# A change to a kernel

A Trainium2 kernel in Tile. Each change is traced through the code before it is run; then its result is given, and at the end why.

## The inputs

From the reference program:

~~~python
D_MODEL = 1024
BATCH = 1
SEQ = 1024
DEPTH = 2
DEC_BATCH = 1
DEC_SEQ = 64
PAST_LEN = 128
CHUNK = 64
N_EVEN = (DEPTH + 1) // 2
N_ODD = DEPTH // 2
A_WIDTH = D_MODEL // 2
A_HEAD_DIM = 64
A_HEADS = A_WIDTH // A_HEAD_DIM
A_DECAY_LORA = 64
A_ICL_LORA = 64
A_GATE_LORA = 128
A_PROJ = 3 * A_WIDTH + A_DECAY_LORA + A_ICL_LORA + A_GATE_LORA
A_NORM_EPS = 64e-5
B_VWIDTH = D_MODEL // 2
B_KWIDTH = B_VWIDTH // 2
B_HEADS = 4
B_KEY_DIM = B_KWIDTH // B_HEADS
B_VAL_DIM = B_VWIDTH // B_HEADS
B_GATE_LORA = 16
B_GATE_NORM = 16.0
B_PROJ = 2 * B_KWIDTH + 2 * B_VWIDTH + B_GATE_LORA
MIX_PROJ = A_PROJ + B_PROJ
C_HEAD_DIM = 64
C_HEADS = D_MODEL // C_HEAD_DIM
C_PAST_CHUNKS = 8
C_PAST_ROWS = C_PAST_CHUNKS * CHUNK
C_BAND = C_PAST_ROWS + CHUNK
C_REL_CLIP = 128
FFN_HIDDEN = ((8 * D_MODEL + 3 * 256 - 1) // (3 * 256)) * 256
LN_EPS = 1e-5
DEEPNORM_ALPHA = (2.0 * DEPTH) ** 0.25
DEEPNORM_BETA = (8.0 * DEPTH) ** -0.25
NEG_INF = -1e30
F32 = jnp.float32
~~~

The reference program's inputs, by name, type and shape:

~~~text
x_prompt: float32 [1, 1024, 1024]
x_sample: float32 [1, 64, 1024]
state_a_wkv: float32 [1, 1, 8, 64, 64]
state_a_shift: float32 [1, 1, 1792]
state_b_gla: float32 [1, 1, 4, 64, 128]
cache_c_k: float32 [1, 1, 16, 128, 64]
cache_c_v: float32 [1, 1, 16, 128, 64]
w_in_mix: float32 [1, 1024, 3344]
a_mu: float32 [1, 1792]
a_w0: float32 [1, 512]
a_w2: float32 [1, 64, 512]
a_a0: float32 [1, 512]
a_a2: float32 [1, 64, 512]
a_g2: float32 [1, 128, 512]
a_k_k: float32 [1, 512]
a_k_a: float32 [1, 512]
a_r_k: float32 [1, 8, 64]
a_ln_w: float32 [1, 512]
a_ln_b: float32 [1, 512]
b_alpha_up: float32 [1, 16, 256]
b_alpha_bias: float32 [1, 256]
b_norm_w: float32 [1, 128]
w_out_mix: float32 [1, 1024, 1024]
c_w_qkv: float32 [1, 1024, 3072]
c_rel_bias: float32 [1, 16, 257]
c_w_o: float32 [1, 1024, 1024]
ln1_w: float32 [2, 1024]
ln1_b: float32 [2, 1024]
ln2_w: float32 [2, 1024]
ln2_b: float32 [2, 1024]
ffn_w_in: float32 [2, 1024, 5632]
ffn_w_out: float32 [2, 2816, 1024]
~~~

## The kernel

This version passes the check below. Parts that the changes do not touch are left out, as marked.

~~~python
from contextlib import ExitStack
from types import SimpleNamespace
import numpy as np
import concourse.bass as bass
import concourse.tile as tile
from concourse import mybir
F32 = mybir.dt.float32
F32R = mybir.dt.float32r
U8 = mybir.dt.uint8
AF = mybir.ActivationFunctionType
ALU = mybir.AluOpType
PS = bass.MemoryType.PSUM
DR = bass.MemoryType.DRAM
D = 1024
# ... lines 15 to 68 left out
class Kern:
# ... lines 70 to 76 left out
    def load_w(self, src, shape):
        nc = self.nc
        raw = self.wp.tile(shape, F32, tag="wr", name="wr", bufs=2)
        self.last_w = nc.sync.dma_start(raw, src).ins
        hi = self.wp.tile(shape, F32R, tag="wh", name="wh", bufs=self.WB)
        lo = self.wp.tile(shape, F32R, tag="wl", name="wl", bufs=self.WB)
# ... lines 83 to 104 left out
    def gemm_ts(self, ps, ws, hi, lo, kts, cols):
        n = len(kts)
        for i, kt in enumerate(kts):
# ... lines 108 to 110 left out
            self.T.matmul(ps, xh, wl, start=False, stop=(lo is None and i == n - 1))
            if lo is not None:
# ... lines 113 to 122 left out
    def setup(self):
        nc, tc, ctx = self.nc, self.tc, self.ctx
        self.WB = 4
# ... lines 126 to 130 left out
        self.wp = ctx.enter_context(tc.tile_pool(name="wp", bufs=2))
# ... lines 132 to 148 left out
        self.NSL, self.slot = 4, 0
# ... lines 150 to 170 left out
    def load_xt(self, hf, src=None, kts=range(8), cols=None, pool=None):
        x, cs = self.xt[hf], cols or slice(0, self.N[hf])
        n = cs.stop - cs.start
        for kt in kts:
            raw = pool.tile([128, n], F32, tag="yr", name="yraw", bufs=8) if pool else self.wp.tile([128, n], F32, tag="wr", name="xraw", bufs=2)
            self.nc.sync.dma_start(raw, self.a[f"xt{hf}"][:, kt, cs] if src is None else src[kt, :, cs])
# ... lines 177 to 242 left out
    def inproj_rwkv(self, hf, pool, w0={}):
        nc, V, A, G, T = self.nc, self.V, self.A, self.G, self.T
        n, c0 = self.N[hf], self.base[hf]
        for ct in (4, 5, 6, 7, 12, 13, 0, 8, 1, 9, 2, 10, 3, 11):
# ... lines 247 to 250 left out
            if ct < 12:
                which, p = ct // 4, ct % 4
                nc.sync.dma_start(self.rkv_d[which, p, :, c0 : c0 + n], xs)
                if which == 1:
# ... lines 255 to 267 left out
            elif ct == 12:
# ... lines 269 to 453 left out
    def rw2(self, sp, u):
# ... lines 455 to 472 left out
        t0 = sp.tile([128, n, 128], F32, tag="t0", name="t0", bufs=1)
# ... lines 474 to 479 left out
        nc.sync.dma_start(t0, self.mats(self.t_d[sl], n))
        u.btt = sp.tile([128, n, 2, 64], F32, tag="btt", name="btt", bufs=3)
        ttt = u.btt[:, :, 0, :]
        for h in range(2):
            A.copy(ttt[QH[h]], t0[QH[h], :, QH[h]])
# ... lines 485 to 491 left out
        for l in range(2):
# ... lines 493 to 496 left out
            if l == 0:
                A.copy(ys, pY)
                for c in range(n):
                    T.matmul(pZ[:, c, :], t0[:, c, :], ys[:, c, :], start=True, stop=True)
# ... lines 501 to 506 left out
    def state(self, sp, p, src=None):
        s = sp.tile([64, 2, 64], F32, tag=f"S{p}", name="S", bufs=2)
        if src is None:
# ... lines 510 to 516 left out
        def st(tag, w, bufs=2, rows=128):
# ... lines 518 to 538 left out
        bs, mv, rstd = st("bs", 12)[:W], st("mv", 4)[:W], st("rstd", 2)[:W]
        u.on = on = st("on", 128)[:W]
# ... lines 541 to 556 left out
        py = self.sbank("py")
# ... lines 558 to 563 left out
    def rwkv(self, hf, sp, n, src, S):
# ... lines 565 to 574 left out
        def three(i):
# ... lines 576 to 580 left out
            elif hf == 0 and c0 == PA - 64 * n:
# ... lines 582 to 655 left out
            y = sp.tile([128, 2, 64], F32, tag="gy", name="gy", bufs=2)
            V.scalar_tensor_tensor(y, ps[:, 256:384].rearrange("p (h s) -> p h s", h=2), self.gnwh, sg[:, :, cs],
                                   op0=ALU.mult, op1=ALU.mult)
            nc.sync.dma_start(self.yg_d[4 + 2 * p : 6 + 2 * p, :, y0 + 64 * c : y0 + 64 * c + 64].rearrange("k p t -> p k t"), y)
        return S
    def gla(self, hf, sp, n, S):
        nc = self.nc
        def tile(p):
            return sp.tile([128, 128], F32, tag=f"gS{p}", name="gS", bufs=2)
        if S is None:
            S = [None, None]
            for p in range(2):
                s = tile(p)
                nc.sync.dma_start(s, self.a["gla0"][p])
                s = self.gla_unit(sp, p, 1, self.base[0] + SMP, s, SMP)
                nc.sync.dma_start(self.a["s_gla"][p], s)
                S[p] = tile(p)
                self.G.memset(S[p], 0.0)
                yield
        for c in range(0, (PA, NB)[hf] // 64, n):
            for p in range(2):
                S[p] = self.gla_unit(sp, p, n, self.base[hf] + 64 * c, S[p], 64 * c)
                yield
        if hf == 0:
            for p in range(2):
                nc.sync.dma_start(self.gla_d[p], S[p])
    def toks(self, hf):
        n = self.N[hf]
        t = [(i, 128 * i, min(128, n - 128 * i)) for i in range((n + 127) // 128)]
        return [t[i] for i in (2, 0, 3, 1, 4)] if self.paired and hf else t
    def load_acc(self, hf, src, pool):
        acc = {}
        for i, t0, m in self.toks(hf):
            acc[i] = pool.tile([128, D], F32, tag="acc", name="acc", bufs=len(self.toks(hf)))
            self.nc.sync.dma_start(acc[i][:m], src[self.base[hf] + t0 : self.base[hf] + t0 + m, :])
        return acc
    def tsg(self, hf, acc, wsrc, pairs, hi, lo, first, after=None, packed=None, between=None):
        def load(nh):
            ws = []
            for pr in pairs:
                h_, l_ = self.load_w(wsrc(nh, pr), [128, 2, 512])
                ws += [(h_[:, j, :], l_[:, j, :]) for j in range(2)]
            return ws
        kts = [2 * pr + j for pr in pairs for j in range(2)]
        def part(ws, nh, i, t0, m):
            two = packed and m == 64
            ps = self.bank()
            if two:
                self.gemm_ts(ps, ws, packed, None, kts, lambda x: x[:, 0:128])
            else:
                self.gemm_ts(ps[:m], ws, hi, lo, kts, lambda x: x[:, t0 : t0 + m])
            a = acc[i][:m, 512 * nh : 512 * nh + 512]
            if first:
                self.V.scalar_tensor_tensor(a, a, ALPHA, ps[:m], op0=ALU.mult, op1=ALU.add)
            else:
                self.V.tensor_tensor(a, a, ps[:m], op=ALU.add)
            if two:
                self.V.tensor_tensor(a, a, ps[m:], op=ALU.add)
        if after is None or between:
            for nh in range(2):
                ws = load(nh)
                for i, t0, m in self.toks(hf):
                    part(ws, nh, i, t0, m)
                    if after and nh:
                        if between is not True:
                            between()
                        after(i)
        else:
            ws = [load(nh) for nh in range(2)]
            for i, t0, m in self.toks(hf):
                for nh in range(2):
                    part(ws[nh], nh, i, t0, m)
                after(i)
    def pack(self, pool):
        xt = self.xt[0]
        xs = pool.tile([128, 8, 128], F32R, tag="xpk", name="xpk", bufs=1)
        self.A.copy(xs[:, :, 0:64], xt.hi[:, :, SMP:])
        self.G.tensor_copy(xs[:, :, 64:128], xt.lo[:, :, SMP:])
        return lambda kt: xs[:, kt, :]
    def proj(self, hf, acc, wname, after, pool=None, between=None):
        xt = self.xt[hf]
# ... lines 737 to 743 stand in the diff
            self.nc.sync.dma_start(gb[:, j, :], bass.AP(tensor=src.tensor, offset=src.offset + layer * D, ap=[[0, 128], [1, D]]))
        V, A, G, T = self.V, self.A, self.G, self.T
        xt = self.xt[hf]
        def tile(i):
            t0 = 128 * i
            m = min(128, self.N[hf] - t0)
            a = acc[i][:m]
            halves = []
            bs = self.ap.tile([128, 2, 6], F32, tag="bs", name="bs", bufs=2)[:m]
            for j in range(2):
                V.bn_stats(bs[:, j, :], a[:, 512 * j : 512 * j + 512])
            mv = self.ap.tile([128, 2], F32, tag="mv", name="mv", bufs=2)[:m]
            V.bn_aggr(mv, bs)
            rstd = self.ap.tile([128, 1], F32, tag="rstd", name="rstd", bufs=2)[:m]
            G.tensor_scalar(rstd, mv[:, 1:2], 1.0, 1e-5, op0=ALU.mult, op1=ALU.add)
            G.tensor_tensor(rstd, rstd, self.mhalf[:m], op=ALU.pow)
            for j in range(2):
                c = slice(512 * j, 512 * j + 512)
                V.scalar_tensor_tensor(a[:, c], a[:, c], mv[:, 0:1], gb[:m, 0, c], op0=ALU.subtract, op1=ALU.mult)
                if j == 0:
                    A.mul(a[:, c], a[:, c], rstd)
                    G.tensor_tensor(a[:, c], a[:, c], gb[:m, 1, c], op=ALU.add)
                else:
                    V.scalar_tensor_tensor(a[:, c], a[:, c], rstd, gb[:m, 1, c], op0=ALU.mult, op1=ALU.add)
                if transpose:
                    ps = self.tpsum()
                    for k in range(4):
                        kt = 4 * j + k
                        T.transpose(ps[:, m * k : m * k + m], a[:, 128 * kt : 128 * kt + 128], self.ident[:m, :m])
                    p3 = ps[:, : 4 * m].rearrange("p (k t) -> p k t", k=4)
                    ks, ts = slice(4 * j, 4 * j + 4), slice(t0, t0 + m)
                    if sums is None:
                        self.split(xt.hi[:, ks, ts], xt.lo[:, ks, ts], p3)
                    else:
# ... lines 778 to 784 stand in the diff
    def ffn(self, hf, layer, acc, hp, after, last=None):
        n, xt, V, A = self.N[hf], self.xt[hf], self.V, self.A
        hs = {}
        done = 0
        for j in range(NHT):
            wg = self.load_w(self.a["w_fi"][layer, j], [128, 8, 128])
            wu = self.load_w(self.a["w_fi"][layer, NHT + j], [128, 8, 128])
            sg = self.banks(hf)
            self.gemm_ws(wg, xt, sg)
            t = hp.tile([128, n], F32, tag="ht", name="ht", bufs=2)
            for ps, c0, w in sg:
                A.activation(t[:, c0 : c0 + w], ps, AF.Tanh, scale=0.5)
                V.scalar_tensor_tensor(t[:, c0 : c0 + w], t[:, c0 : c0 + w], 1.0, ps, op0=ALU.add, op1=ALU.mult)
            su = self.banks(hf)
            self.gemm_ws(wu, xt, su)
            for ps, c0, w in su:
                V.scalar_tensor_tensor(t[:, c0 : c0 + w], t[:, c0 : c0 + w], 0.5, ps, op0=ALU.mult, op1=ALU.mult)
            hh = hp.tile([128, SMP + 128 if hf == 0 else n], F32R, tag="hh", name="hh", bufs=self.HB)
            hl = hp.tile([128, SMP if hf == 0 else n], F32R, tag="hl", name="hl", bufs=self.HB)
            A.copy(hh[:, :n], t)
            m = hl.shape[1]
            V.tensor_tensor(hl, t[:, :m], hh[:, :m].bitcast(F32), op=ALU.subtract)
            if hf == 0:
                V.tensor_tensor(hh[:, n : n + 64], t[:, m:n], hh[:, m:n].bitcast(F32), op=ALU.subtract)
            hs[j] = (hh, hl)
            end = j + 1
            if end in self.GROUPS:
                self.tsg(hf, acc, lambda nh, pr: self.a["w_fo"][layer, nh, pr], range(done // 2, end // 2),
                         lambda kt: hs[kt][0], lambda kt: hs[kt][1], done == 0, after() if end == NHT else None,
                         (lambda kt: hs[kt][0][:, SMP : SMP + 128]) if hf == 0 else None, last)
                for i in range(done, end):
                    del hs[i]
                done = end
            yield j
    def s_operands(self, pool, tmp):
        V, A = self.V, self.A
        hi, lo = self.xt[1].hi, self.xt[1].lo
        H = slice(0, 320), slice(320, 640)
        K = slice(0, 4), slice(4, 8)
        x = {"A11": [(t[:, K[0], H[0]]) for t in (hi, lo)], "A12": [(t[:, K[1], H[0]]) for t in (hi, lo)],
             "A22": [(t[:, K[1], H[1]]) for t in (hi, lo)], "S1": [(t[:, K[0], H[1]]) for t in (hi, lo)]}
        for n in ("S2", "S3", "S4"):
            x[n] = [pool.tile([128, 4, 320], F32R, name=n + p, tag=n + p) for p in "hl"]
        held = set()
        def put(n, cs, src, eng=None):
            self.split(x[n][0][:, :, cs], x[n][1][:, :, cs], src, eng)
        def chunk(q, p):
            cs = slice(64 * (q % 5), 64 * (q % 5) + 64)
            own, other = (("A11", "A12"), ("S1", "A22"))[:: 1 if q < 5 else -1]
            here = (q + 5) % 10 in held
            for n, src in zip(own, p):
                if n != "S1" or not here:
                    put(n, cs, src)
            if not here:
                held.add(q)
                return
            def tmp_(n):
                return tmp.tile([128, 4, 64], F32, tag=n, name=n, bufs=1)
            def back(n, t):
                V.tensor_tensor(t, x[n][0][:, :, cs].bitcast(F32), x[n][1][:, :, cs].bitcast(F32), op=ALU.add)
                return t
            c, s, t = tmp_("sc"), tmp_("ss"), tmp_("st")
            u, v = tmp_("su"), s
            if q < 5:
                a11, a12 = p
                back("S1", c)
                V.tensor_tensor(s, c, back("A22", t), op=ALU.add)
            else:
                a11, a12 = back("A11", t), None
                A.copy(c, p[0])
                V.tensor_tensor(s, p[1], c, op=ALU.add)
            put("S1", cs, s, self.G)
            V.tensor_tensor(c, a11, c, op=ALU.subtract)
            put("S3", cs, c, self.G)
            V.tensor_tensor(u, s, a11, op=ALU.subtract)
            put("S2", cs, u, self.G)
            V.tensor_tensor(v, a12 or back("A12", t), u, op=ALU.subtract)
            put("S4", cs, v, self.G)
        def sums(i, p1, p2):
            for e in range(2):
                chunk(2 * i + e, [p[:, :, 64 * e : 64 * e + 64] for p in (p1, p2)])
        return x, sums
    def s_weights(self, j, layer, turn):
        V, A, G, nc = self.V, self.A, self.G, self.nc
# ... lines 869 to 875 stand in the diff
            hi, lo = turn("wh", F32R)[:, :m], turn("wl", F32R)[:, :m]
            A.copy(hi, src)
            V.tensor_tensor(lo, src, hi.bitcast(F32), op=ALU.subtract)
            for i, n in enumerate(names):
                B[n] = hi[:, 4 * i : 4 * i + 4], lo[:, 4 * i : 4 * i + 4]
        put(("B11", "B21"), g)
        G.tensor_tensor(g[:, b1], u[:, b1], g[:, b1], op=ALU.subtract)
        G.tensor_tensor(u[:, b1], u[:, b2], u[:, b1], op=ALU.subtract)
        put(("B22",), u[:, b2])
        G.tensor_tensor(u[:, b2], u[:, b2], g[:, b1], op=ALU.subtract)
        put(("T3", "T2"), u)
# ... lines 887 to 897 stand in the diff
                for kt in range(4):
                    T.matmul(ps, wh[:, kt, :], xh[:, kt, :], start=(first and kt == 0), stop=False, skip_group_check=True)
                    T.matmul(ps, wh[:, kt, :], xl[:, kt, :], start=False, stop=False, skip_group_check=True)
                    T.matmul(ps, wl[:, kt, :], xh[:, kt, :], start=False, stop=(kt == 3), skip_group_check=True)
            def tmp(n, w=320):
                return hp.tile([128, w], F32, tag=n, name=n, bufs=2)
            t = tmp("ht", 640)
            t1, t2 = t[:, :320], t[:, 320:]
            c1, c2, c3 = tmp("c1"), tmp("c2"), tmp("c3")
            product(pa, "A11", "B11", True)
            A.copy(c1, pa)
            product(pc, "S1", "T1", True)
            product(pb, "S2", "T2", True)
            V.tensor_tensor(c1, pb, c1, op=ALU.add)
            V.tensor_tensor(c2, pc, c1, op=ALU.add)
            product(pd, "S3", "T3", True)
            V.tensor_tensor(c3, pd, c2, op=ALU.add)
            product(pe, "S4", "B22", True)
            V.tensor_tensor(c2, pe, c2, op=ALU.add)
            product(pa, "A12", "B21", False)
            A.activation(t1, pa, AF.Tanh, scale=0.5)
            V.scalar_tensor_tensor(t1, t1, 1.0, pa, op0=ALU.add, op1=ALU.mult)
            G.tensor_tensor(t1, t1, c2, op=ALU.mult)
            product(pd, "A22", "T4", False)
            V.tensor_tensor(c1, pd, c1, op=ALU.add)
            A.activation(t2, c1, AF.Tanh, scale=0.5)
            V.scalar_tensor_tensor(t2, t2, 1.0, c1, op0=ALU.add, op1=ALU.mult)
            G.tensor_tensor(t2, t2, c3, op=ALU.mult)
            hh, hl = hidden(j)
            A.activation(hh, t, AF.Copy, scale=0.5)
            V.scalar_tensor_tensor(hl, t, 0.5, hh.bitcast(F32), op0=ALU.mult, op1=ALU.subtract)
            hs[j] = hh, hl
            end = j + 1
            if end in self.GROUPS:
                self.tsg(1, acc, lambda nh, pr: self.a["w_fo"][layer, nh, pr], range(done // 2, end // 2),
                         lambda kt: hs[kt][0], lambda kt: hs[kt][1], done == 0, after() if end == NHT else None)
                for i in range(done, end):
                    del hs[i]
                done = end
    def bias_setup(self, pool):
        nc = self.nc
        r = pool.tile([128, NA], F32, tag="ht", name="r", bufs=2)[0:16, 0:384]
        nc.sync.dma_start(r[:, 127:384], self.a["rel_flip"])
        self.V.tensor_copy(r[:, 0:127], r[:, 127:128].to_broadcast([16, 127]))
        nc.sync.dma_start(self.brow_d, r)
    def bias_copies(self, h):
        self.nc.sync.dma_start(self.bias_d[h], self.brow_d[h : h + 1, :].to_broadcast([128, 384]))
    def cache_setup(self, pool):
        nc, T = self.nc, self.T
        for q in range(4):
            cv = pool.tile([128, 4, 64], F32, tag="ck", name="cv", bufs=1)
            nc.sync.dma_start(cv, self.a["ck_v"][4 * q : 4 * q + 4].rearrange("h t d -> t h d"))
            hl = pool.tile([128, 4, 2, 64], F32R, tag="ckh", name="cvh", bufs=1)
            self.split(hl[:, :, 0, :], hl[:, :, 1, :], cv)
            nc.sync.dma_start(self.vd[1024:1152, 512 * q : 512 * q + 512], hl.rearrange("t h l d -> t (h l d)").bitcast(F32))
        for q in range(2):
            ck = pool.tile([128, 8, 64], F32, tag="ck", name="ck", bufs=1)
            nc.sync.dma_start(ck, self.a["ck_k"][8 * q : 8 * q + 8].rearrange("h t d -> t h d"))
            ps = self.tpsum()
            for k in range(4):
                T.transpose(ps[:, 128 * k : 128 * k + 128], ck[:, 2 * k : 2 * k + 2, :].rearrange("t h d -> t (h d)"), self.ident)
            hi = pool.tile([128, 512], F32R, tag="ckh", name="ckh", bufs=1)
            lo = pool.tile([128, 512], F32R, tag="ckl", name="ckl", bufs=1)
# ... lines 961 to 966 left out
    def qk(self, hf, hp, pool, bufs):
        nc, V, A, T, n, xt = self.nc, self.V, self.A, self.T, self.N[hf], self.xt[hf]
        c0 = self.base[hf]
        for ct in (hp, 8 + hp):
# ... lines 971 to 993 left out
            if hf == 0:
# ... lines 995 to 997 left out
                nc.sync.dma_start(self.a["s_k"][2 * hp : 2 * hp + 2].rearrange("h t d -> t h d"),
                                  kt.rearrange("t (h d) -> t h d", h=2))
            else:
# ... lines 1001 to 1004 left out
                for h in range(2):
                    nc.sync.dma_start(self.a["p_k"][2 * hp + h].rearrange("(j t) d -> t j d", j=4), kt[:, :, h, :])
    def vproj(self, hf, pool, bufs):
        nc, A, V, xt = self.nc, self.A, self.V, self.xt[hf]
        packed = self.pack(pool) if hf == 0 else None
        for nh in range(2):
# ... lines 1011 to 1014 left out
            for i, t0, m in self.toks(hf):
# ... lines 1016 to 1021 left out
                else:
                    self.gemm_ts(ps, ws, xt.h, xt.l, list(range(8)), lambda x: x[:, t0 : t0 + m])
                    f = None
                if hf == 1:
                    r0 = PA + t0
                    dst = self.a["p_v"][8 * nh : 8 * nh + 8, r0 - 512 : r0 - 512 + m, :] if r0 >= 512 else None
                elif t0 == SMP:
                    r0 = 1152
                    dst = self.a["s_v"][8 * nh : 8 * nh + 8]
                else:
                    r0, dst = t0, None
                hl = pool.tile([128, 8, 2, 64], F32R, tag="vh", name="vh", bufs=bufs)
                self.split(hl[:m, :, 0, :], hl[:m, :, 1, :], (ps if f is None else f)[:m].rearrange("t (h d) -> t h d", h=8))
                nc.sync.dma_start(self.vd[r0 : r0 + m, 1024 * nh : 1024 * nh + 1024], hl[:m].rearrange("t h l d -> t (h l d)").bitcast(F32))
                if dst is not None:
                    if f is None:
# ... lines 1038 to 1040 left out
    def attention(self, hf, hp, sp, parts=None):
# ... lines 1042 to 1049 left out
        vs = slice(256 * hp, 256 * hp + 256)
# ... lines 1051 to 1057 left out
        tiles = []
        for q in range((PA, NB)[hf] // 128):
            qt = q + kt0 * hf
            tiles.append((128 * q, 128, [(k, 128 * k, 128) for k in range(max(0, qt - 4), qt + 1)]))
        groups = [tiles[:3], tiles[3:]] if hf else [tiles, [(SMP, 64, [(kt0, PA, 128), (kt0 + 1, PA + 128, 64)])]]
        for h in range(2):
            rows = slice(128 * hp + 64 * h, 128 * hp + 64 * h + 64)
# ... lines 1065 to 1075 left out
            bd = self.bias_d[2 * hp + h]
# ... lines 1077 to 1081 left out
            for grp in groups:
                ng, first = len(grp), grp[0][2][0][0]
                if parts is None:
                    ph, pl = (sp.tile([128, 9, 128], F32R, tag=t, name=t, bufs=self.PB) for t in ("ph", "pl"))
                else:
                    ph, pl = parts[self.turn % len(parts)]
                    self.turn += 1
# ... lines 1089 to 1091 left out
                    b0 = bw - nk if m == 128 else bw - 256
                    qc = slice(q0, q0 + m)
                    np_ = 2 if nk > 512 else 1
                    w = nk // np_
                    sps = self.at_ps.tile([128, 2, 512], F32, tag="s", name="sps", bufs=1)
                    for pz in range(np_):
                        kc = slice(k0 + w * pz, k0 + w * pz + w)
                        T.matmul(sps[:m, pz, :w], qs[:, 0, qc], ks[:, kc], start=True, stop=False)
                        T.matmul(sps[:m, pz, :w], qs[:, 1, qc], ks[:, kc], start=False, stop=True)
                    s = sp.tile([128, bw], F32, tag="s", name="s", bufs=self.QB)
                    mx = sp.tile([128, 4], F32, tag="mx", name="mx", bufs=2)
                    V.tensor_tensor_reduce(
                        s[:m, :nk].rearrange("p (z w) -> p z w", z=np_), sps[:m, :np_, :w],
                        bias[:m, b0 : b0 + nk].rearrange("p (z w) -> p z w", z=np_), 1.0, NEG * 3,
                        op0=ALU.add, op1=ALU.max, accum_out=mx[:m, 0:1])
                    V.tensor_scalar(mx[:m, 1:2], mx[:m, 0:1], -1.0, None, op0=ALU.mult)
                    A.activation(s[:m, :nk], s[:m, :nk], AF.Exp, bias=mx[:m, 1:2], accum_out=mx[:m, 2:3])
                    V.reciprocal(mx[:m, 3:4], mx[:m, 2:3])
                    G.tensor_scalar(s[:m, :nk], s[:m, :nk], mx[:m, 3:4], None, op0=ALU.mult)
                    for j0 in range(0, len(keys), 4):
                        js = keys[j0 : j0 + 4]
                        tp = self.at_ps.tile([128, 512], F32, tag="t", name="tp", bufs=3)
                        for j, (k, _, kk) in enumerate(js):
                            T.transpose(tp[:kk, 128 * j : 128 * j + m], s[:m, 128 * (j0 + j) : 128 * (j0 + j) + kk], self.ident[:m, :m])
                        cnt = len(js)
                        a0 = (js[0][0] - first) * ng + i
                        if m == 128:
                            ops = [(slice(a0, a0 + (cnt - 1) * ng + 1, ng), slice(0, cnt), 128)]
                        else:
                            ops = [(slice(j, j + 1), slice(j, j + 1), kk) for j, (k, _, kk) in enumerate(js)]
                        for dst, src, kk in ops:
                            t3 = tp[:kk].rearrange("p (j q) -> p j q", q=128)[:, src, :m]
                            hi = ph[:kk, dst, :m]
                            A.copy(hi, t3)
                            V.tensor_tensor(pl[:kk, dst, :m], t3, hi.bitcast(F32), op=ALU.subtract)
                op = self.at_ps.tile([128, 512], F32, tag="t", name="op", bufs=3)
                cover = {}
                for i, (q0, m, keys) in enumerate(grp):
                    for k, _, kk in keys:
                        cover.setdefault(k, []).append((i, m, kk))
                order = sorted(cover, key=lambda k: -len(cover[k]))
                for x, k in enumerate(order):
                    i0, (i1, m, kk) = cover[k][0][0], cover[k][-1]
                    a0 = (k - first) * ng
                    wv = vt[:kk, k, h, :]
                    oo = op[:, 128 * i0 : 128 * i1 + m]
                    for l, p in enumerate((ph, pl)):
                        pp = p[:kk, a0 + i0 : a0 + i1 + 1, :m]
                        T.matmul(oo, wv, pp, start=(x + l == 0), stop=(x + l == len(order)))
                q0 = grp[0][0]
                q1 = grp[-1][0] + grp[-1][1]
                t = sp.tile([64, 384], F32, tag="ot", name="ot", bufs=1)
                A.copy(t[:, : q1 - q0], op[64:128, : q1 - q0])
                V.tensor_tensor(o[64 * h : 64 * h + 64, q0:q1], op[0:64, : q1 - q0], t[:, : q1 - q0], op=ALU.add)
        if hf == 0:
            self.split(xt.h(hp), xt.l(hp), o)
        else:
            nc.scalar.dma_start(self.og_d[hp], o)
    def run(self):
        nc, tc, a = self.nc, self.tc, self.a
        self.setup()
        self.wkv_d = self.dp.tile([4, 128, 64], F32, name="wkv_d", tag="wkv_d")
# ... lines 1154 to 1160 stand in the diff
        mc = es_scan.enter_context(tc.tile_pool(name="mc", bufs=1, side="right"))
        es_yr = ExitStack()
        yp = es_yr.enter_context(tc.tile_pool(name="yr", bufs=1))
        w0 = {4: self.load_w(a["w_in"][4], [128, 8, 128])}
        self.load_xt(0, pool=yp)
        for ct in (5, 6):
            w0[ct] = self.load_w(a["w_in"][ct], [128, 8, 128])
        one = es_one.enter_context(tc.tile_pool(name="one", bufs=1))
        self.mixer_consts(mc, one)
        self.inproj_rwkv(0, one, w0)
        sc = es_scan.enter_context(tc.tile_pool(name="sc", bufs=1, side="right"))
        self.IF = 4
        r = self.rwkv(0, sc, 2, None, [])
        for _ in range(4):
            next(r)
        self.inproj_gla(0, one)
        g = self.gla(0, sc, 1, None)
        for _ in r:
            next(g, None)
        for _ in g:
            pass
        self.xt[1] = self.xt_tiles_in(es_one.enter_context(tc.tile_pool(name="xb", bufs=1, side="right")), 8 - NA * 8 // NB)
        self.load_xt(1)
        self.inproj_gla(1, one)
        self.inproj_rwkv(1, one)
        nc.sync.dma_start(a["s_shift"].rearrange("c p -> p c"), self.shS)
        nc.sync.dma_start(a["p_shift"].rearrange("c p -> p c"), self.shP)
        es_one.close()
        self.load_xt(0, self.yg_d, (4, 5, 6, 7, 0, 1, 2, 3), pool=yp)
        es_yr.close()
        self.ap = self.ctx.enter_context(tc.tile_pool(name="ap", bufs=1))
        es_a = ExitStack()
        pa = es_a.enter_context(tc.tile_pool(name="accA", bufs=1))
        acc0 = self.load_acc(0, a["x"], pa)
        xd = lambda hf: (lambda t0, m: self.x_d[self.base[hf] + t0 : self.base[hf] + t0 + m, :])
        gS = []
        for p in range(2):
            s = sc.tile([128, 128], F32, tag=f"gS{p}", name="gS", bufs=2)
            nc.sync.dma_start(s, self.gla_d[p])
            gS.append(s)
        S = []
        g = self.gla(1, sc, 1, gS)
        r = self.rwkv(1, sc, 2, self.wkv_d, S)
        for _ in range(self.PRE):
            next(r)
            next(g)
        self.proj(0, acc0, "w_om", self.layer_norm(0, acc0, "ln1", 0), pa)
        for _ in r:
            next(g, None)
        for _ in g:
            pass
        hp = es_a.enter_context(tc.tile_pool(name="hpA", bufs=1))
        for j in self.ffn(0, 0, acc0, hp, lambda: self.layer_norm(0, acc0, "ln2", 0, xd(0))):
            if j == 6:
                self.bias_setup(hp)
            if 12 <= j < 20:
                for h in range(2 * j - 24, 2 * j - 22):
                    self.bias_copies(h)
            if j == 8:
                with tc.tile_pool(name="as", bufs=1) as asp:
                    self.cache_setup(asp)
        for p in range(4):
            self.wkv_out(sc, S[p], a["p_wkv"][2 * p : 2 * p + 2])
        for p in range(2):
            nc.sync.dma_start(a["p_gla"][p], gS[p])
        es_a.close()
        es_scan.close()
        self.both = True
        xbp = self.ctx.enter_context(tc.tile_pool(name="xb2", bufs=1, side="right"))
        self.xt[1] = self.xt_tiles(xbp, 1)
        es_b = ExitStack()
        accp = es_b.enter_context(tc.tile_pool(name="accB", bufs=1))
        with tc.tile_pool(name="qp", bufs=1) as qp:
            self.vproj(0, qp, 2)
            for hp in range(8):
                if hp == self.JX:
                    with tc.tile_pool(name="yr1", bufs=1, side="right") as yp:
                        self.load_xt(1, self.yg_d, (4, 5, 6, 7, 0, 1, 2, 3), pool=yp)
                    acc1 = self.load_acc(1, a["x"], accp)
                self.qk(0, hp, qp, 2)
        es_ps.close()
        es_at = ExitStack()
        self.at_ps = es_at.enter_context(tc.tile_pool(name="atps", bufs=1, space=PS))
        self.tpsum = lambda: self.at_ps.tile([128, 512], F32, tag="t", name="tps", bufs=3)
        self.proj(1, acc1, "w_om", self.layer_norm(1, acc1, "ln1", 0))
        with tc.tile_pool(name="at0", bufs=1, side="right") as atp:
            for hp in range(8):
                self.attention(0, hp, atp)
        hp = es_b.enter_context(tc.tile_pool(name="hpB", bufs=1))
        f = self.ffn(1, 0, acc1, hp, lambda: self.layer_norm(1, acc1, "ln2", 0, xd(1)))
        for _ in range(self.JO):
            next(f)
        accA = self.ctx.enter_context(tc.tile_pool(name="accA1", bufs=1, side="right"))
        acc0 = self.load_acc(0, self.x_d, accA)
        with tc.tile_pool(name="xs", bufs=1, side="right") as xsp:
            self.proj(0, acc0, "w_o", self.layer_norm(0, acc0, "ln1", 1), xsp)
        for _ in f:
            pass
        es_b.close()
        es_a = ExitStack()
        with tc.tile_pool(name="at1", bufs=1, side="right") as atp:
            es_p = ExitStack()
            pp = es_p.enter_context(tc.tile_pool(name="pp", bufs=1, side="right"))
            pp = [pp.tile([128, 18, 128], F32R, tag=t, name=t, bufs=1) for t in ("ph", "pl")]
            with tc.tile_pool(name="vp1", bufs=1, side="right") as qp:
                self.vproj(1, qp, 2)
            with tc.tile_pool(name="qp1", bufs=1, side="right") as qp:
                for hp in range(8):
                    self.qk(1, hp, qp, 2)
                    if hp in self.AQ:
                        self.attention(1, self.AQ.index(hp), atp, [pp])
            es_p.close()
# ... lines 1273 to 1280 stand in the diff
                    next(f)
        es_at.close()
        self.gp2 = self.ctx.enter_context(tc.tile_pool(name="gp2", bufs=1, space=PS))
        self.tpsum = self.bank
        for j in f:
            if j == self.JM:
                accp = self.ctx.enter_context(tc.tile_pool(name="accB1", bufs=1, side="right"))
                self.xt[1] = self.xt_tiles(xbp, 1)
                with tc.tile_pool(name="yr2", bufs=1, side="right") as yp, tc.issue_after(self.last_w):
                    self.load_xt(1, self.og_d, (4, 5, 6, 7, 0, 1, 2, 3), pool=yp)
                self.paired = True
                acc1 = self.load_acc(1, self.x_d, accp)
                xs, sums = self.s_operands(self.ctx.enter_context(tc.tile_pool(name="sx", bufs=1, side="right")),
                                           self.ctx.enter_context(tc.tile_pool(name="st", bufs=1, side="right")))
                self.proj(1, acc1, "w_o", self.layer_norm(1, acc1, "ln1", 1, sums=sums), between=lambda: next(f, None))
        es_a.close()
        hp = self.ctx.enter_context(tc.tile_pool(name="hpB1", bufs=1))
        outB = lambda t0, m: a["y_p"][PA + t0 : PA + t0 + m, :]
        spaces = [[t.rearrange("p k t -> p (k t)")[:, NB * i : NB * i + NB] for t in (self.xt[0].hi, self.xt[0].lo)] for i in range(5)]
        turns = {"wr": 0, "wh": 0, "wl": 0}
        def turn(kind, dt):
# ... lines 1302 to 1313 stand in the diff
    d = {"x": x}
    xt = x.T.reshape(8, 128, NA + NB).transpose(1, 0, 2)
    d["xt0"], d["xt1"] = xt[:, :, :NA], xt[:, :, NA:]
    def ws(w):
        return w.reshape(8, 128, -1, 128).transpose(2, 1, 0, 3)
    def ts(w):
        return w.reshape(w.shape[0] // 256, 2, 128, -1, 512).transpose(3, 0, 2, 1, 4)
    wi = g("w_in_mix")[0]
    ga = 1792
    d["w_in"] = ws(np.concatenate([wi[:, :ga], wi[:, ga : ga + 512], wi[:, ga + 1040 :]], 1))
    d["w_gv"] = ts(wi[:, ga + 512 : ga + 1024])[0]
    d["w_xa"] = wi[:, ga + 1024 : ga + 1040].reshape(8, 128, 16).transpose(1, 0, 2)
    d["up2"] = np.concatenate([g("b_alpha_up")[0]] * 2, 0)
    col = lambda v: v.reshape(-1, 128).T
    d["vec"] = np.concatenate(
        [col(g(n).reshape(-1)) for n in ("a_mu", "a_w0", "a_a0", "a_k_k", "a_k_a", "a_r_k")]
        + [col(g(n).reshape(-1)) for n in ("a_ln_w", "a_ln_b", "b_alpha_bias", "b_norm_w", "state_a_shift")], 1)
    z = np.zeros((64, 512), np.float32)
    d["w2z"] = np.concatenate([g("a_w2")[0], z], 0)
    d["a2z"] = np.concatenate([z, g("a_a2")[0]], 0)
    d["g2"] = g("a_g2")[0]
    d["wkv0"] = g("state_a_wkv").reshape(8, 64, 64).transpose(0, 2, 1).reshape(4, 128, 64)
    d["gla0"] = g("state_b_gla").reshape(2, 128, 128)
    d["w_om"] = ts(g("w_out_mix")[0])
    wq = g("c_w_qkv")[0]
    d["w_qk"] = ws(wq[:, :2048])
    d["w_v"] = ts(wq[:, 2048:])
    d["w_o"] = ts(g("c_w_o")[0])
    d["rel_flip"] = g("c_rel_bias")[0][:, ::-1]
    d["ck_k"], d["ck_v"] = g("cache_c_k").reshape(16, 128, 64), g("cache_c_v").reshape(16, 128, 64)
    d["w_fi"] = np.stack([ws(w) for w in g("ffn_w_in")])
    d["w_fo"] = np.stack([ts(w) for w in g("ffn_w_out")])
    for n in ("ln1_w", "ln1_b", "ln2_w", "ln2_b"):
        d[n] = g(n)
    for n, c in make_consts().items():
        d["c_" + n] = c
    return {n: np.ascontiguousarray(v) for n, v in d.items()}
OUTS = (("y_p", (D, D)), ("y_s", (64, D)), ("p_wkv", (8, 64, 64)), ("p_shift", (14, 128)), ("p_gla", (2, 128, 128)),
        ("p_k", (16, 512, 64)), ("p_v", (16, 512, 64)), ("s_wkv", (8, 64, 64)), ("s_shift", (14, 128)),
        ("s_gla", (2, 128, 128)), ("s_k", (16, 64, 64)), ("s_v", (16, 64, 64)))
SHAPES = ((1, 1024, D), (1, 64, D), (1, 1, 8, 64, 64), (1, 1, 1792), (1, 1, 4, 64, 128), (1, 1, 16, 512, 64),
          (1, 1, 16, 512, 64), (1, 1, 8, 64, 64), (1, 1, 1792), (1, 1, 4, 64, 128), (1, 1, 16, 64, 64), (1, 1, 16, 64, 64))
def kernel(**inputs):
    import concourse.bacc as bacc
    from concourse.bass_utils import run_bass_kernel_spmd
    nc = bacc.Bacc("TRN2", target_bir_lowering=False, num_devices=1)
    arrays, aps = {}, {}
    for n, arr in layout(inputs).items():
        arrays[f"in_{n}"] = arr
        aps[n] = nc.dram_tensor(f"in_{n}", arr.shape, mybir.dt.from_np(arr.dtype), kind="ExternalInput").ap()
    for i, (n, shape) in enumerate(OUTS):
        aps[n] = nc.dram_tensor(f"out_{i}_dram", shape, F32, kind="ExternalOutput").ap()
    with tile.TileContext(nc, schedule_with_timeline_sim=True) as tc, ExitStack() as ctx:
        Kern(ctx, tc, aps).run()
    r = run_bass_kernel_spmd(nc, [arrays], core_ids=[0])
    return tuple(np.asarray(r.results[0][f"out_{i}_dram"]).reshape(s) for i, s in enumerate(SHAPES))
~~~

## The check

Each version is built for the chip and then run in the instruction-level simulator with its race detector on. The run must end, and the outputs must be finite and agree with the reference within bounds. A version can fail by a data race, a semaphore race, a deadlock, NaN or inf, wrong values, a read of memory that it has not written, or a refusal by the build. The simulator fills memory that was never written with NaN and refuses most reads of bytes that still belong to an earlier tile. Tile gives a tile its slot at its first write; tiles of one tag take their slots in the order in which the code first writes them, while other ready work may be reordered; a deadlock over slots is found when the kernel is built.

## Change 1, to the kernel above

~~~diff
--- before.py
+++ after.py
@@ -737,7 +737,7 @@
         packed = self.pack(pool) if pool else None
         for i, g in enumerate((1, 0)):
             self.tsg(hf, acc, lambda nh, pr: self.a[wname][nh, pr], (2 * g, 2 * g + 1), xt.h, xt.l, i == 0, after if i else None, packed, between)
-    def layer_norm(self, hf, acc, which, layer, out=None, transpose=True, sums=None):
+    def layer_norm(self, hf, acc, which, layer, out=None, transpose=True, sums=None, later=None):
         gb = self.ap.tile([128, 2, D], F32, tag="gb", name="gb", bufs=1)
         for j, s in enumerate("wb"):
             src = self.a[f"{which}_{s}"]
@@ -778,7 +778,9 @@
                         halves.append(p3)
             if sums is not None:
                 sums(i, *halves)
-            if out is not None:
+            if out is not None and later is not None:
+                later.append(lambda: self.nc.sync.dma_start(out(t0, m), a))
+            elif out is not None:
                 self.nc.sync.dma_start(out(t0, m), a)
         return tile
     GROUPS = (4, 8, 12, 16, 18, 22)
@@ -869,7 +871,7 @@
         B = {}
         g, u = (turn("wr", F32) for _ in range(2))
         for t, c in ((g, j), (u, NHT + j)):
-            nc.sync.dma_start(t, self.a["w_fi"][layer, c])
+            self.last_w = nc.sync.dma_start(t, self.a["w_fi"][layer, c]).ins
         b1, b2 = slice(0, 4), slice(4, 8)
         def put(names, src):
             m = src.shape[1]
@@ -887,11 +889,15 @@
         G.tensor_tensor(g[:, b2], g[:, b2], u[:, b2], op=ALU.subtract)
         put(("T1", "T4"), g)
         return B
-    def s_ffn(self, layer, acc, x, hp, hidden, turn, after):
+    def s_ffn(self, layer, acc, x, hp, hidden, turn, after, later):
         V, A, G, T = self.V, self.A, self.G, self.T
         hs, done = {}, 0
         for j in range(NHT):
             B = self.s_weights(j, layer, turn)
+            if j == 1:
+                with self.tc.issue_after(self.last_w):
+                    for store in later:
+                        store()
             pa, pb, pc, pd, pe = (self.bank()[:, :320] for _ in range(5))
             def product(ps, xn, bn, first):
                 (xh, xl), (wh, wl) = x[xn], B[bn]
@@ -1154,7 +1160,7 @@
         self.gla_d = self.dp.tile([2, 128, 128], F32, name="gla_d", tag="gla_d")
         self.JX = 6
         self.PB, self.QB, self.turn, self.AQ = 1, 2, 0, (1, 4)
-        self.HB, self.PRE, self.JO, self.JM = 5, 4, 16, 14
+        self.HB, self.PRE, self.JO, self.JM = 5, 4, 16, 17
         es_scan, es_one, es_ps = ExitStack(), ExitStack(), ExitStack()
         self.sp_ps = es_ps.enter_context(tc.tile_pool(name="scps", bufs=1, space=PS))
         self.tpsum = lambda: self.sbank("tps")
@@ -1273,8 +1279,9 @@
             ph, pl = (xbp.tile([128, 40, 128], F32R, tag=t, name=t, bufs=1) for t in ("xh1", "xl1"))
             parts = [(ph[:, o : o + 18], pl[:, o : o + 18]) for o in (0, 18)]
             hp = es_a.enter_context(tc.tile_pool(name="hpA1", bufs=1))
+            later = []
             outA = lambda t0, m: a["y_s"] if t0 == SMP else a["y_p"][t0 : t0 + m, :]
-            f = self.ffn(0, 1, acc0, hp, lambda: self.layer_norm(0, acc0, "ln2", 1, outA, transpose=False), True)
+            f = self.ffn(0, 1, acc0, hp, lambda: self.layer_norm(0, acc0, "ln2", 1, outA, transpose=False, later=later), True)
             for hp in range(len(self.AQ), 8):
                 self.attention(1, hp, atp, parts)
                 for _ in range(2):
@@ -1302,12 +1309,12 @@
             n = turns[kind]
             turns[kind] += 1
             if kind == "wr":
-                pool, tag, bufs = ((self.wp, "wr", 2), (accA, "acc", 4))[n // 2 % 2]
+                pool, tag, bufs = ((self.wp, "wr", 2), (accA, "acc", 4))[n > 3 and n // 2 % 2]
             else:
-                pool, tag, bufs = (((self.wp, kind, self.WB),) * 4 + ((hp, kind, 1), (accA, "acc", 4)))[n % 6]
+                pool, tag, bufs = (((self.wp, kind, self.WB),) * 4 + ((hp, kind, 1), (accA, "acc", 4)))[n % 6 if n > 11 else n % 5]
             return pool.tile([128, 8, 128], dt, tag=tag, name=kind, bufs=bufs)
         self.s_ffn(1, acc1, xs, hp, lambda j: spaces[j % 5], turn,
-                   lambda: self.layer_norm(1, acc1, "ln2", 1, outB, transpose=False))
+                   lambda: self.layer_norm(1, acc1, "ln2", 1, outB, transpose=False), later)
 def layout(inputs):
     g = lambda n: np.asarray(inputs[n])
     x = np.concatenate([g("x_prompt")[0, :PA], g("x_sample")[0], g("x_prompt")[0, PA:]], 0)
~~~

### Trace

1. The hunks, in order.
   - `layer_norm` gains `later=None`; no buffer is touched.
   - Its tail appends a closure with the output DMA of `a` when `later` is given, instead of issuing the DMA.
   - `s_weights` records `self.last_w` from its `w_fi` DMAs into the `wr` tiles.
   - `s_ffn` takes `later` and issues the stores at `j == 1`, after `s_weights(1)`, inside `issue_after(self.last_w)`.
   - `JM` goes from 14 to 17. This moves the block holding `self.proj(1, acc1, "w_o", ...)` relative to the generator `f`, and touches tags `gb`, `bs`, `mv`, `rstd`, `wr`, `wh`, `wl`.
   - `later = []` is created and passed to the `ln2` norm of `acc0`.
   - `turn` keeps the first trips away from pool `accA`, and `later` is passed to `s_ffn`.

2. Sizes. `NB` is 640, from the halves `slice(0, 320), slice(320, 640)`. `NA + NB` is 1088, so `NA` is 448 and `SMP` is 384. `toks(0)` has four tiles (128, 128, 128, 64). `toks(1)` has five, in the order 2, 0, 3, 1, 4 once `self.paired` is true. `FFN_HIDDEN` is 8959 // 768 * 256 = 2816, which is 22 tiles of 128, agreeing with the last entry of `GROUPS`; `NHT` is 22.

3. Does the closure `lambda: self.nc.sync.dma_start(out(t0, m), a)` bind late to a wrong tile? `t0`, `m` and `a` are locals of one call of `tile(i)`, and none is rebound after it is set. Each call makes its own cells, so the four closures name four different tiles. The result is sound.

4. Does a new tile take an `acc` slot of `accA` before the stores are traced? `turn("wr")` is called twice per `j`. For n = 0..3 the selector `n > 3 and n // 2 % 2` is False, index 0, pool `wp`. For n = 4, 5 it is 0. For n = 6 (`j` = 3) it is 1, which is `accA`. For `wh` and `wl`, four calls per `j`: n = 0..11 use `n % 5`, so index 4 at most (`hp`) at n = 4 and n = 9. From n = 12 `n % 6` gives index 5 first at n = 17, in `j` = 4. The stores come at `j` = 1, so every `accA` reuse is later in the code. That closes it.

5. Do the new `wh` choices starve? `j` = 0 takes four `wp` slots. `j` = 1 takes `hp` and then three of `wp`; `j` = 2 takes one `wp`, one `hp`, two `wp`; `j` = 3 takes four `wp`. No trip needs more than `WB = 4` of `wp` or one of `hp` at once, and each trip's products release them. No cycle arises here. The `wr` pair of `j` = 1 takes the two `wp` slots after trip 0's `put` and `G.tensor_tensor` reads.

6. `last_w` in `s_weights` is set at both loads, and `issue_after` is entered after `s_weights(1)`. The edge goes from the sync load of `u` to the sync stores. That load needs slots released by trip 0, none of which waits for a store. No cycle there.

7. `JM = 17`. The generator `f = self.ffn(0, 1, acc0, hp, ..., True)` is advanced two steps for each of six head pairs, so j = 0..11 have been yielded. `for j in f` then yields 12, 13, ..., 17. At 17, `proj(1, ...)` is called with `between=lambda: next(f, None)`. The first `tsg` has `after` None, so `if after and nh` never fires. The second fires once per token tile for `nh` = 1: five calls to `next(f, None)`, each just before `after(i)`.

8. By hand, for the second `tsg`:
   - tile 2: `next(f)` runs j = 18, then `after(2)`;
   - tile 0: j = 19, then `after(0)`;
   - tile 3: j = 20, then `after(3)`;
   - tile 1: j = 21, then `after(1)`;
   - tile 4: the generator ends and gives None, then `after(4)`.

   With 14 the five calls ran j = 15..19, leaving 20 and 21 for after `proj`. Now j = 21 runs inside `proj`.

9. What does j = 21 do? `end` is 22, in `GROUPS` and equal to `NHT`, so `after() if end == NHT else None` calls `layer_norm(0, acc0, "ln2", 1, ...)` before the yield. Its first lines create `gb = self.ap.tile([128, 2, D], F32, tag="gb", name="gb", bufs=1)` and write it by DMA. Since `last` is True, `tsg` then runs `after(i)` for all four tiles of `acc0` within this step.

10. Is the single `gb` slot free then? The `ln1` norm was built as an argument of `proj`, so its `gb` holds the one slot. It is still read by `after(1)` and `after(4)`, both later in the code: `V.scalar_tensor_tensor(a[:, c], a[:, c], mv[:, 0:1], gb[:m, 0, c], ...)`. The `ln2` `gb` DMA must therefore wait until those two calls have run.

11. Can the scheduler run `after(1)` and `after(4)` of `ln1` ahead of the stalled `ln2` work? Reordering of ready work would allow it if only `gb` were concerned. The statistics tiles have to be tested too: `mv` and `rstd` come from `self.ap` under shared tags with `bufs=2`. In code order the first writes of `mv` are: `ln1` tiles 2, 0, 3, then `ln2` tiles 0, 1, 2, 3 of `acc0`, then `ln1` tiles 1 and 4.

12. The `ln2` `mv` tiles can be written without `gb`, since `bn_stats` and `bn_aggr` read only `acc0`. Their release needs `V.scalar_tensor_tensor(..., mv[:, 0:1], gb[:m, 0, c], ...)`, which reads the new `gb`. So `ln2` tiles 0 and 1 fill both `mv` slots and stay there; `ln2` tile 2 cannot be first written. `ln1` tile 1 comes still later in the tag's order and cannot get a slot.

13. The ring: the `ln2` `gb` waits for the last reads of the `ln1` `gb`; those reads need `mv` for `ln1` tiles 1 and 4; those `mv` tiles come after four `ln2` tiles of the same tag; the `ln2` tiles keep the two slots until the `ln2` `gb` is written. `rstd` repeats it, its reads also following the `gb` read on `a`. No schedule that keeps the tag order breaks this ring.

14. Remaining places. The weights across `between` fit: `proj` keeps two `wh` pairs for `nh` = 1, and a step of `f` needs two (`wg`, `wu`, or two pairs of `w_fo`), total 4 of `WB = 4`. Pushing j = 20 and 21 inside leaves the outer `for j in f` nothing, which is legal for an exhausted generator. `later` would be filled before `s_ffn`.

15. Weighing. The deferred stores and the slot choices hold. The move of `JM` to 17 nests the whole `ln2` norm of `acc0` between the fourth and fifth tile of the `ln1` norm, over one `gb` slot and two `mv` slots. The cycle holds on every schedule and should be found while the kernel is built, before any value is computed. The forecast is a deadlock over slots.

Verdict before the run: it deadlocks (chance of passing: 4 in 100).

### Result

The version deadlocked.

~~~text
DeadlockException: Deadlock detected!
Tile wr_29265 (needed by I-29267, InstDMACopy from kernel.py::874) is waiting for a slot of tag 'acc' of pool 'accA1' (bufs=4); all of that tag's slots are held by acc_20265, acc_20267, acc_20269, acc_20271.
Tile gb_28547 (needed by I-28548, InstDMACopy from kernel.py::744) is waiting for a slot of tag 'gb' (without tag= or offset=, a tile's tag is its name) of pool 'ap' (bufs=1); all of that tag's slots are held by gb_27802.
Tile wr_28999 (needed by I-29001, InstDMACopy from kernel.py::874) is waiting for a slot of tag 'wr' (without tag= or offset=, a tile's tag is its name) of pool 'wp' (bufs=2); all of that tag's slots are held by wr_28868, wr_28869.
Tile bs_28736 (needed by I-28737, InstBNStats from kernel.py::754) is waiting for a slot of tag 'bs' (without tag= or offset=, a tile's tag is its name) of pool 'ap' (bufs=2); all of that tag's slots are held by bs_28699, bs_28723.
Tile mv_28702 (needed by I-28703, InstBNStatsAggregate from kernel.py::756) is waiting for a slot of tag 'mv' (without tag= or offset=, a tile's tag is its name) of pool 'ap' (bufs=2); all of that tag's slots are held by mv_28648, mv_28675.
Tile wh_28883 (needed by I-28885, InstTensorCopy from kernel.py::879) is waiting for a slot of tag 'wh' (without tag= or offset=, a tile's tag is its name) of pool 'wp' (bufs=4); all of that tag's slots are held by wh_28059, wh_28066, wh_28872, wh_28878.
If the tiles on a line above must be live at the same time, raise bufs= for their tag or give some of them another tag.
  line 1373, in kernel: with tile.TileContext(nc, schedule_with_timeline_sim=True) as tc, ExitStack() as ctx:
~~~

## Trying a fix

Steps 9 to 13 found this ring: `gb_28547` waits for `gb_27802`, and `bs_28736` and `mv_28702` wait for their two held slots. The `acc` line is downstream. A repair must keep step 21 out of `proj`; bounding `between` does so and keeps `JM` at 17.

~~~diff
--- before.py
+++ after.py
@@ -1300,5 +1300,6 @@
                 xs, sums = self.s_operands(self.ctx.enter_context(tc.tile_pool(name="sx", bufs=1, side="right")),
                                            self.ctx.enter_context(tc.tile_pool(name="st", bufs=1, side="right")))
-                self.proj(1, acc1, "w_o", self.layer_norm(1, acc1, "ln1", 1, sums=sums), between=lambda: next(f, None))
+                steps = iter(range(self.JM + 1, NHT - 1))
+                self.proj(1, acc1, "w_o", self.layer_norm(1, acc1, "ln1", 1, sums=sums), between=lambda: next(steps, None) and next(f))
         es_a.close()
         hp = self.ctx.enter_context(tc.tile_pool(name="hpB1", bufs=1))
~~~

`range(18, 21)` allows three nested steps, j = 18 to 20; step 21 follows in the outer loop, when all five `ln1` tiles are traced. The `gb`, `bs` and `mv` orders then have no ring. No space is added, and `wh` still peaks at four. The remaining risk is a fault hidden behind this one in the deferred stores or in the left-out lines; their printed slot order shows none. Chance of passing: 86 in 100.

The patched version passed the check.

The run confirms that three nested steps end the deadlock and that the deferred stores and slot choices pass; it tests no hunk alone, and the patched version was not run on a chip. The patch cures the fault and gives up nesting j = 21 inside `proj`. "A repair must keep step 21 out of `proj`" is too strong: separate tags for the `ln2` norm would also break this ring, untested and with more space. Steps 9 to 13 did not name `bs`, as the try says they did; the message adds it: `bs_28736` waits behind two `bs` tiles of the same stalled queue. No other printed place shows the slip.

## Why change 1 failed

The rule that decides is that tiles of one tag are first written in code order, and a slot is freed only after its tile's last use. The inner `ln2` norm therefore cannot get past its `gb` reads while the `ln1` norm has tiles to come, and its own tiles meanwhile fill the two `mv` slots for which those `ln1` tiles queue. Before the change `JM` = 14 protected these lines: the five nested calls ended at j = 19, so the `ln2` norm was built after `proj`.

On a chip. The build stops while the instructions are being ordered, so no program exists and nothing reaches a chip.

The trace in hindsight. The forecast was right. Steps 8 and 9 decided it by counting the advances up to the one that reaches `after()`, and steps 10 to 13 closed the ring. Step 12 is loose in saying that `bn_aggr` reads only `acc0`: it reads `bs`, which `bn_stats` makes from `acc0` without `gb`. Step 15 is wrong in placing the `ln2` norm between the fourth and fifth tile of the `ln1` norm: by step 8 it comes before `after(1)`, between the third and the fourth, as step 11 has it. The ring is the same. The patched version keeps the deferred stores and the `turn` choices of steps 3 to 6, and its pass agrees with those closings.

To carry over. When a constant shifts where a generator is advanced inside another phase, run the count to the last advance and see whether any of those steps opens a tile of a tag whose every slot the surrounding phase still has to read. Then see whether what the surrounding phase has left to do needs tiles that queue, in code order, behind tiles that such a step cannot release.
